# Prompt attention: reordering of the transposed-probability evacuations, the pair-end waits and the first sample-phase weight copies across ScalarE, VectorE and TensorE

A Trainium2 kernel in raw Bass, reviewed for correctness before it was run.

## The reference

~~~python
import math
import jax, jax.numpy as jnp
from jax import lax
import numpy as np
D_MODEL = 1024
BATCH = 1
SEQ = 1024
DEPTH = 1
DEC_BATCH = 8
DEC_SEQ = 8
PAST_LEN = 2048
PAGE_SIZE = 128
N_HEADS = 8
NOPE_DIM = 64
ROPE_DIM = 32
V_HEAD = 64
Q_LORA = 384
KV_LORA = 256
ATTN_WIDTH = N_HEADS * V_HEAD
CONV_CH = 512
CONV_K = 31
IN_WIDTH = Q_LORA + KV_LORA + ROPE_DIM + 2 * CONV_CH
MIX_WIDTH = ATTN_WIDTH + CONV_CH
D_FF = ((8 * D_MODEL // 3 + 255) // 256) * 256
PLE_DIM = 256
ROPE_THETA = 10000.0
Q_BLOCK = 128
EPS = 1e-6
NEG_INF = -1e30
SCALE = 1.0 / math.sqrt(NOPE_DIM + ROPE_DIM)
kernel_name = "hymba_conformer_mla_decoder_step"
F32 = jnp.float32
def rms_norm(x, g):
    xf = x.astype(F32)
    y = xf * lax.rsqrt(jnp.mean(xf * xf, axis=-1, keepdims=True) + EPS)
    return (y * g.astype(F32)).astype(x.dtype)
def layer_norm(x, g, b):
    xf = x.astype(F32)
    mu = jnp.mean(xf, axis=-1, keepdims=True)
    var = jnp.mean(jnp.square(xf - mu), axis=-1, keepdims=True)
    y = (xf - mu) * lax.rsqrt(var + EPS) * g.astype(F32) + b.astype(F32)
    return y.astype(x.dtype)
def rope_tables(pos):
    inv = 1.0 / (ROPE_THETA ** (jnp.arange(0, ROPE_DIM, 2, dtype=F32) / ROPE_DIM))
    ang = pos.astype(F32)[:, None] * inv[None, :]
    return jnp.cos(ang), jnp.sin(ang)
def apply_rope(x, cos, sin):
    x1, x2 = jnp.split(x.astype(F32), 2, axis=-1)
    return jnp.concatenate([x1 * cos - x2 * sin, x2 * cos + x1 * sin], axis=-1).astype(x.dtype)
def mixer_inputs(h, pos, lp):
    z = h @ lp["w_in"]
    c_q, c_kv, k_pe, u = jnp.split(z, [Q_LORA, Q_LORA + KV_LORA, Q_LORA + KV_LORA + ROPE_DIM], axis=-1)
    c_q = rms_norm(c_q, lp["q_lora_norm"])
    q = (c_q @ lp["w_uq"]).reshape(*c_q.shape[:-1], N_HEADS, NOPE_DIM + ROPE_DIM)
    cos, sin = rope_tables(pos)
    q_nope = rms_norm(q[..., :NOPE_DIM], lp["q_nope_norm"])
    q_pe = apply_rope(rms_norm(q[..., NOPE_DIM:], lp["q_pe_norm"]), cos[:, None], sin[:, None])
    c_kv = rms_norm(c_kv, lp["kv_norm"])
    k_pe = apply_rope(rms_norm(k_pe, lp["k_pe_norm"]), cos, sin)
    return q_nope, q_pe, c_kv, k_pe, u
def expand_kv(c_kv, lp):
    k_nope = (c_kv @ lp["w_uk"]).reshape(*c_kv.shape[:-1], N_HEADS, NOPE_DIM)
    k_nope = rms_norm(k_nope, lp["k_nope_norm"])
    v = (c_kv @ lp["w_uv"]).reshape(*c_kv.shape[:-1], N_HEADS, V_HEAD)
    return k_nope, v
def attn_scores(q_nope, q_pe, k_nope, k_pe):
    s = jnp.einsum("bqhd,bkhd->bhqk", q_nope, k_nope).astype(F32)
    s = s + jnp.einsum("bqhr,bkr->bhqk", q_pe, k_pe).astype(F32)
    return s * SCALE
def attend_prompt(q_nope, q_pe, c_kv, k_pe, lp):
    B, T = q_nope.shape[:2]
    k_nope, v = expand_kv(c_kv, lp)
    kpos = jnp.arange(T)
    def block(i):
        s0 = i * Q_BLOCK
        qn = lax.dynamic_slice_in_dim(q_nope, s0, Q_BLOCK, axis=1)
        qp = lax.dynamic_slice_in_dim(q_pe, s0, Q_BLOCK, axis=1)
        sc = attn_scores(qn, qp, k_nope, k_pe)
        qpos = s0 + jnp.arange(Q_BLOCK)
        sc = jnp.where(kpos[None, :] <= qpos[:, None], sc, NEG_INF)
        p = jax.nn.softmax(sc, axis=-1)
        return jnp.einsum("bhqk,bkhd->bqhd", p.astype(v.dtype), v)
    o = lax.map(block, jnp.arange(T // Q_BLOCK))
    return jnp.moveaxis(o, 0, 1).reshape(B, T, ATTN_WIDTH)
def online_update(carry, sc, v):
    m, l, acc = carry
    m_new = jnp.maximum(m, jnp.max(sc, axis=-1))
    alpha = jnp.exp(m - m_new)
    p = jnp.exp(sc - m_new[..., None])
    l = l * alpha + jnp.sum(p, axis=-1)
    acc = acc * alpha[..., None] + jnp.einsum("bhqk,bkhd->bhqd", p, v.astype(F32))
    return (m_new, l, acc)
def attend_sample(q_nope, q_pe, c_kv, k_pe, cache_ckv, cache_kpe, page_table, layer, lp):
    Bd, Tq = q_nope.shape[:2]
    init = (jnp.full((Bd, N_HEADS, Tq), NEG_INF, F32),
            jnp.zeros((Bd, N_HEADS, Tq), F32),
            jnp.zeros((Bd, N_HEADS, Tq, V_HEAD), F32))
    def page_step(carry, pages):
        ckv = cache_ckv[layer, pages]
        kpe = cache_kpe[layer, pages]
        k_nope, v = expand_kv(ckv.astype(q_nope.dtype), lp)
        sc = attn_scores(q_nope, q_pe, k_nope, kpe.astype(q_pe.dtype))
        return online_update(carry, sc, v), None
    carry, _ = lax.scan(page_step, init, page_table.T)
    k_nope, v = expand_kv(c_kv, lp)
    sc = attn_scores(q_nope, q_pe, k_nope, k_pe)
    idx = jnp.arange(Tq)
    sc = jnp.where(idx[None, :] <= idx[:, None], sc, NEG_INF)
    m, l, acc = online_update(carry, sc, v)
    o = (acc / l[..., None]).astype(q_nope.dtype)
    return jnp.transpose(o, (0, 2, 1, 3)).reshape(Bd, Tq, ATTN_WIDTH)
def conv_mixer(u, conv_state, lp):
    a, g = jnp.split(u, 2, axis=-1)
    glu = a * jax.nn.sigmoid(g)
    xc = jnp.concatenate([conv_state.astype(glu.dtype), glu], axis=1)
    y = lax.conv_general_dilated(xc, lp["conv_w"][:, None, :].astype(glu.dtype), (1,), "VALID",
                                 dimension_numbers=("NWC", "WIO", "NWC"),
                                 feature_group_count=CONV_CH) + lp["conv_b"]
    y = jax.nn.silu(layer_norm(y, lp["conv_ln_g"], lp["conv_ln_b"]))
    return y, xc[:, -(CONV_K - 1):]
def layer_forward(x, pe, pos, conv_state, attend, lp):
    h = rms_norm(x, lp["norm_mix"])
    q_nope, q_pe, c_kv, k_pe, u = mixer_inputs(h, pos, lp)
    attn = attend(q_nope, q_pe, c_kv, k_pe)
    conv, new_conv = conv_mixer(u, conv_state, lp)
    mix = jnp.concatenate([rms_norm(attn, lp["norm_out_attn"]), rms_norm(conv, lp["norm_out_conv"])], axis=-1)
    x = x + mix @ lp["w_out"]
    h = rms_norm(x, lp["norm_ffn"])
    x = x + (jax.nn.silu(h @ lp["w_gate"]) * (h @ lp["w_up"])) @ lp["w_down"]
    x = x + jax.nn.sigmoid(rms_norm(x, lp["norm_ple"]) @ lp["w_ple_gate"]) * (pe @ lp["w_ple_proj"])
    return x, c_kv, k_pe, new_conv
def setup_inputs(seed: int = 0) -> dict:
    key = jax.random.key(seed)
    ks = iter(jax.random.split(key, 48))
    def nrm(shape, scale=1.0):
        return jax.random.normal(next(ks), shape, F32) * scale
    def gain(n):
        return 1.0 + nrm((DEPTH, n), 0.05)
    n_pages = PAST_LEN // PAGE_SIZE
    n_used = DEC_BATCH * n_pages
    n_pool = n_used + n_used // 4
    page_table = jax.random.permutation(next(ks), n_pool)[:n_used].reshape(DEC_BATCH, n_pages).astype(jnp.int32)
    return {
        "x_prompt": nrm((BATCH, SEQ, D_MODEL)),
        "x_sample": nrm((DEC_BATCH, DEC_SEQ, D_MODEL)),
        "cache_ckv": nrm((DEPTH, n_pool, PAGE_SIZE, KV_LORA)),
        "cache_kpe": nrm((DEPTH, n_pool, PAGE_SIZE, ROPE_DIM)),
        "state_conv": nrm((DEPTH, DEC_BATCH, CONV_K - 1, CONV_CH), 0.5),
        "page_table": page_table,
        "p_prompt": nrm((DEPTH, BATCH, SEQ, PLE_DIM)),
        "p_sample": nrm((DEPTH, DEC_BATCH, DEC_SEQ, PLE_DIM)),
        "norm_mix": gain(D_MODEL),
        "w_in": nrm((DEPTH, D_MODEL, IN_WIDTH), D_MODEL ** -0.5),
        "q_lora_norm": gain(Q_LORA),
        "w_uq": nrm((DEPTH, Q_LORA, N_HEADS * (NOPE_DIM + ROPE_DIM)), Q_LORA ** -0.5),
        "kv_norm": gain(KV_LORA),
        "w_uk": nrm((DEPTH, KV_LORA, N_HEADS * NOPE_DIM), KV_LORA ** -0.5),
        "w_uv": nrm((DEPTH, KV_LORA, N_HEADS * V_HEAD), KV_LORA ** -0.5),
        "q_nope_norm": gain(NOPE_DIM),
        "k_nope_norm": gain(NOPE_DIM),
        "q_pe_norm": gain(ROPE_DIM),
        "k_pe_norm": gain(ROPE_DIM),
        "conv_w": nrm((DEPTH, CONV_K, CONV_CH), CONV_K ** -0.5),
        "conv_b": nrm((DEPTH, CONV_CH), 0.02),
        "conv_ln_g": gain(CONV_CH),
        "conv_ln_b": nrm((DEPTH, CONV_CH), 0.02),
        "norm_out_attn": gain(ATTN_WIDTH),
        "norm_out_conv": gain(CONV_CH),
        "w_out": nrm((DEPTH, MIX_WIDTH, D_MODEL), MIX_WIDTH ** -0.5),
        "norm_ffn": gain(D_MODEL),
        "w_gate": nrm((DEPTH, D_MODEL, D_FF), D_MODEL ** -0.5),
        "w_up": nrm((DEPTH, D_MODEL, D_FF), D_MODEL ** -0.5),
        "w_down": nrm((DEPTH, D_FF, D_MODEL), D_FF ** -0.5),
        "norm_ple": gain(D_MODEL),
        "w_ple_gate": nrm((DEPTH, D_MODEL, D_MODEL), D_MODEL ** -0.5),
        "w_ple_proj": nrm((DEPTH, PLE_DIM, D_MODEL), PLE_DIM ** -0.5),
    }
def reference(x_prompt, x_sample, cache_ckv, cache_kpe, state_conv, page_table, p_prompt, p_sample,
              norm_mix, w_in, q_lora_norm, w_uq, kv_norm, w_uk, w_uv, q_nope_norm, k_nope_norm,
              q_pe_norm, k_pe_norm, conv_w, conv_b, conv_ln_g, conv_ln_b, norm_out_attn, norm_out_conv,
              w_out, norm_ffn, w_gate, w_up, w_down, norm_ple, w_ple_gate, w_ple_proj):
    B, T = x_prompt.shape[:2]
    Bd, Tq = x_sample.shape[:2]
    pos_prompt = jnp.arange(T)
    pos_sample = PAST_LEN + jnp.arange(Tq)
    zero_conv = jnp.zeros((B, CONV_K - 1, CONV_CH), x_prompt.dtype)
    xp, xs = x_prompt, x_sample
    ckv_p, kpe_p, conv_p, ckv_s, kpe_s, conv_s = [], [], [], [], [], []
    for i in range(DEPTH):
        lp = {
            "norm_mix": norm_mix[i], "w_in": w_in[i], "q_lora_norm": q_lora_norm[i], "w_uq": w_uq[i],
            "kv_norm": kv_norm[i], "w_uk": w_uk[i], "w_uv": w_uv[i], "q_nope_norm": q_nope_norm[i],
            "k_nope_norm": k_nope_norm[i], "q_pe_norm": q_pe_norm[i], "k_pe_norm": k_pe_norm[i],
            "conv_w": conv_w[i], "conv_b": conv_b[i], "conv_ln_g": conv_ln_g[i], "conv_ln_b": conv_ln_b[i],
            "norm_out_attn": norm_out_attn[i], "norm_out_conv": norm_out_conv[i], "w_out": w_out[i],
            "norm_ffn": norm_ffn[i], "w_gate": w_gate[i], "w_up": w_up[i], "w_down": w_down[i],
            "norm_ple": norm_ple[i], "w_ple_gate": w_ple_gate[i], "w_ple_proj": w_ple_proj[i],
        }
        att_p = lambda qn, qp, ckv, kpe, lp=lp: attend_prompt(qn, qp, ckv, kpe, lp)
        att_s = lambda qn, qp, ckv, kpe, lp=lp, i=i: attend_sample(qn, qp, ckv, kpe, cache_ckv, cache_kpe,
                                                                   page_table, i, lp)
        xp, c1, k1, v1 = layer_forward(xp, p_prompt[i], pos_prompt, zero_conv, att_p, lp)
        xs, c2, k2, v2 = layer_forward(xs, p_sample[i], pos_sample, state_conv[i], att_s, lp)
        ckv_p.append(c1); kpe_p.append(k1); conv_p.append(v1)
        ckv_s.append(c2); kpe_s.append(k2); conv_s.append(v2)
    return (xp, xs, jnp.stack(ckv_p), jnp.stack(kpe_p), jnp.stack(conv_p),
            jnp.stack(ckv_s), jnp.stack(kpe_s), jnp.stack(conv_s))
_drawn_inputs = setup_inputs
def setup_inputs(seed=0):
    import zlib
    import numpy as np
    out = dict(_drawn_inputs(seed))
    spreads = {}
    factors = {'q_pe_norm': 6.385,
     'conv_ln_b': 5.203,
     'norm_ple': 8.0,
     'q_nope_norm': 4.556,
     'k_nope_norm': 3.422}
    for name, (base, spread) in spreads.items():
        noise = np.random.default_rng([zlib.crc32(name.encode()), seed]).standard_normal(out[name].shape)
        drawn = base * np.exp(spread * noise) if base else spread * noise
        out[name] = __import__('jax').numpy.asarray(drawn.astype(out[name].dtype))
    for name, factor in factors.items():
        out[name] = (out[name] * factor).astype(out[name].dtype)
    return out
~~~

## The kernel before

This version passed the check below.

Parts that the change does not touch are left out, as marked.

~~~python
from contextlib import ExitStack, contextmanager
import numpy as np
import concourse.bass as bass
from concourse import mybir
P = 128
DM = 1024
SEQ = 1024
NSEQ, TQ = 8, 8
NS = NSEQ * TQ
PAST, PAGE = 2048, 128
NPAGE = PAST // PAGE
NH, DN, DR, DV = 8, 64, 32, 64
DQ = DN + DR
QL, KL = 384, 256
CC, CK = 512, 31
HIST = CK - 1
INW = QL + KL + DR + 2 * CC
DFF = 2816
PLE = 256
EPS = 1e-6
SCALE = 1.0 / float(np.sqrt(np.float32(DN + DR)))
NEG = -1e30
TILES = SEQ // P
NT = TILES + 1
NTOK = SEQ + NS
KC = DM // P
LC = KL // P
CCH = CC // P
HALF = 512
GROUPS = DFF // (2 * P)
KT = DFF // P // 2
DN_PRODUCTS = ["P1", "P6", "P7", "P5", "P4", "P3", "P2"]
DN_SAMPLE = {"P1": 0, "P2": 0, "P3": 1}
DN_STEPS = [step for p in DN_PRODUCTS for k in range(KT) for step in
            [(p, k)] + ([("B12", k)] if p == "P3" and k in (0, 2, 4, 6, 8) else []) + ([("B12", k + 1)] if p == "P3" and k == KT - 2 else [])]
DN_LEFT = {"P1": 0, "P2": 1, "P4": 2, "P5": 3, "P6": 4, "P7": 5, "P3": 6}
DN_RIGHT = {"P5": 0, "P7": 1, "P4": 2, "P6": 3}
DN_PLAIN = {"P1": (0, 0), "B12": (0, 1), "P2": (1, 0), "P3": (1, 1)}
DN_BANKS = {p: ((6, 7, 2, 5), (3, 4, 1, 0))[i % 2] for i, p in enumerate(DN_PRODUCTS)}
DN_S_BANK = {"P1": 0, "P3": 6, "P2": 3}
DN_ADDS = {"P1": [(0, 0), (0, 1), (1, 0), (1, 1)], "P6": [(0, 1), (1, 0), (1, 1)], "P7": [(1, 0), (1, 1)], "P5": [(0, 1), (1, 1)],
           "P4": [(1, 0)], "P3": [(0, 1)], "P2": [(0, 0)]}
DN_TILES = [(p, t) for p in DN_PRODUCTS for t in (["s"] if p in DN_SAMPLE else []) + list(range(4))]
DN_EVAC = {tile: i + 1 for i, tile in enumerate(DN_TILES)}
DN_DONE = {tile: i + 1 for i, tile in enumerate(tile for tile in DN_TILES if tile[1] != 3)}
DN_RING, DN_LEAD = 6, 3
STEPS = TILES * NH // 2
SPLITS = [(0, -1), (0, 1), (1, -1), (1, 1), (0, 0), (1, 0)]
SPLIT_FOR = {(1, 0): 2, (0, 0): 5, (1, 1): 4, (0, 1): 6}
PART_PAGES = (0, 4, 8)
STAT_PAGES = ((0, 4), (4, 8), (8, 12), (12, 14), (14, 16))
NSTAT = len(STAT_PAGES)
FIRST_TAP_PAGES = (0, 1, 2, 4, 6, 8, 9, 10, 14)
TAP_PAGES = (4, 6, 8, 9, 9, 9, 10, 13, 14)
PART_LOADS = (4 * 16, (4 + NPAGE) * 16, 8 * 16)
HT = 64
NHT = NTOK // HT
PAIRS = DFF // P
TH = NTOK // 2
TC = TH // 2
KH = KC // 2
GATE_LOADS = 64
SUM_PARTS = {"a": (0, 224), "b": (224, 352), "c": (352, 480), "d": (480, TH)}
PARTS = {"A": (0, TC), "B": (TC, TH)}
PRODUCTS = ["P1", "P2", "P6", "P5", "P7", "P3", "P4"]
NP = len(PRODUCTS)
LEFT = {"P1": "A11", "P6": "S2", "P2": "A12", "P5": "S1", "P7": "S3", "P3": "S4", "P4": "A22"}
RIGHT = {"P1": "B11", "P6": "T2", "P2": "B21", "P5": "T1", "P7": "T3", "P3": "B22", "P4": "T4"}
PRODUCT_BANK = {"P1": 0, "P2": 2, "P6": 4, "P5": 6, "P7": 0, "P3": 2, "P4": 4}
FIRST_PRODUCTS = [(0, "P1"), (0, "P2"), (1, "P1"), (1, "P2"), (0, "P3"), (0, "P6"), (0, "P5"), (0, "P7"), (0, "P4"),
                  (1, "P6"), (1, "P5"), (1, "P7"), (1, "P3"), (1, "P4")]
FIRST_LEFT = [(0, "A11"), (0, "A12"), (0, "S2"), (1, "A11"), (1, "A12"), (0, "S4"), (0, "S1"), (0, "S3"), (0, "A22"),
              (1, "S2"), (1, "S1"), (1, "S3"), (1, "S4"), (1, "A22")]
FIRST_RESULTS = [(0, "C11"), (1, "C11"), (0, "U2"), (0, "V5"), (0, "C22"), (0, "U3"), (0, "C12"), (0, "C21"),
                 (1, "U2"), (1, "V5"), (1, "C22"), (1, "U3"), (1, "C12"), (1, "C21")]
RESULTS = ["C11", "U2", "V5", "C22", "U3", "C12", "C21"]
FIRST_SUMS = [(0, "S3"), (0, "S1"), (0, "S2"), (0, "S4"), (1, "S3"), (1, "S1"), (1, "S2"), (1, "S4")]
HIGH_B = ["B11A", "B11B", "B21A", "B21B", "B22A", "T2A", "B22B", "T2B", "T1A", "T1B", "T3A", "T3B", "T4A", "T4B"]
B_DVE = ["low B11A", "low B11B", "low B21A", "T1a", "T2a", "low B21B", "T1b", "T3a", "T2b", "T3b", "T4a",
         "T1c", "T2c", "T3c", "low B22A", "T1d", "T2d", "T3d", "low B22B", "T4b", "low T2A", "T4c", "T4d", "low T2B",
         "low T1A", "low T1B", "low T3A", "low T3B", "low T4A", "low T4B"]
LATW = QL + KL + DR
LAT = QL // P + LC
ZCOLS = ((0, QL), (QL, KL + DR))
GBLOCKS = [(0, 256), (256, 384), (640, 448)]
GTILES = [2, 5, NT]
UNITS = [(0, 0), (1, 0), (0, 1), (1, 1), (0, 2), (1, 2), (2, 0), (2, 1), (2, 2), (3, 0), (3, 1), (3, 2)]
NU = len(UNITS)
YQ = NSEQ // 4
QC = NH // 2 * TQ
CW = NH // 2 * DN + 2 * QC
WO_ORDER = [0, 1, 6, 7, 2, 3, 4, 5]
W_ORDER = ["gw0g", "gw0a", "gw1", "wl0", "wl1", "wl2", "wl3", "gw2", "gw3", "wq", "wk", "wv", "cw"] + [f"cq{b}" for b in range(NSEQ)] + [f"wo{k}" for k in WO_ORDER]
CHUNK_AFTER = [1, 4, 6]
SEQ_TILES = [TILES] + list(range(TILES))
OUT_TILES = [7, 6, 0, 1, 2, 3, 4, 5, TILES]
PLE_TILES = [2, 3, 4, 5, 0, 1, 6, TILES, 7]
WO_PAGE = dict(zip(WO_ORDER, (3, 4, 8, 9, 9, 13, 14)))
# ... lines 99 to 101 left out
ALU = mybir.AluOpType
ACT = mybir.ActivationFunctionType
AXX = mybir.AxisListType.X
COLS = {}
# ... lines 106 to 108 left out
NCOL = sum(k for _, k in COLS.values())
# ... lines 110 to 124 left out
def build(nc, A, O):
    ctx = ExitStack()
    with ctx:
        ctx.enter_context(nc.allow_non_contiguous_dma("weights by slices, gains broadcast"))
        def sb(name, shape, dt=F32):
            return ctx.enter_context(nc.sbuf_tensor(name, shape, dt))
        def sem(name):
            return ctx.enter_context(nc.semaphore(name))
# ... lines 133 to 137 left out
        def late(name, at, n, dt):
            with ExitStack() as places:
                if at:
                    places.enter_context(nc.sbuf_tensor(name + "_before", [P, at], F32))
                w = places.enter_context(nc.sbuf_tensor(name, [P, n], dt))
# ... lines 143 to 156 left out
        with nc.sbuf_tensor("prob_s", [P, 2, 512], F32) as prob_s:
# ... lines 158 to 171 left out
        with nc.sbuf_tensor("wo_hi7", [P, DM], F32R) as wo_hi7:
            pass
        w_uk = sb("w_uk", [P, LC, NH * DN])
        with nc.sbuf_tensor("wo_hi6", [P, DM], F32R) as wo_hi6:
# ... lines 176 to 178 left out
        with nc.sbuf_tensor("arena", [P, arena_cols], F32) as arena:
            pass
        def window(name, at, shape, dt):
            n = int(np.prod(shape))
            with ExitStack() as places:
                if at:
                    places.enter_context(nc.sbuf_tensor(name + "_before", [P, at], F32))
                w = places.enter_context(nc.sbuf_tensor(name, [P, n], dt))
# ... lines 187 to 216 left out
        R = Region(0)
# ... lines 218 to 221 left out
        R = Region(0)
# ... lines 223 to 225 left out
        R = Region(lo_at)
# ... lines 227 to 229 left out
        R = Region(scr_at)
# ... lines 231 to 237 left out
        R = Region(scr_at)
        tap_rows = R.take(CC)[0:CK, :]
        gain_rows = R.take(P)[0:NCOL, :]
        R = Region(y0_at)
# ... lines 242 to 246 left out
        R = Region(shared_end)
# ... lines 248 to 266 left out
        R = Region(ring_at)
# ... lines 268 to 273 left out
        R = Region(shared_end)
        mix_tok = R.take(NT, 2 * CC)
        attn_tok, conv_tok = mix_tok[:, :, 0:CC], mix_tok[:, :, CC:2 * CC]
        V = conv_tok
# ... lines 278 to 283 left out
        R = Region(b_keep_end - 2 * CC)
# ... lines 285 to 288 left out
        R = Region(b_keep_end)
# ... lines 290 to 293 left out
        R = Region(0)
# ... lines 295 to 300 left out
        R = Region(b_keep_end)
# ... lines 302 to 329 left out
        R = Region(lo_at + TILES * NH * P)
# ... lines 331 to 335 left out
        R = Region(s_self_end)
        k_hi = [[R.take_split(f"k_hi1{hp}", SEQ) for hp in range(2)]]
        q_hi = [[[Region(spare[2 * hp + a]).take_split(f"q_hi1{hp}{a}", 512) for a in range(2)] for hp in range(2)]]
        R = Region(cw_end)
# ... lines 340 to 342 left out
        R = Region(0)
        x2 = R.take(NT, DM)
        assert R.at <= s_low_end
        R = Region(NT * DM)
# ... lines 347 to 351 left out
        R = Region(w_out_end)
# ... lines 353 to 364 left out
        F = {}
# ... lines 366 to 368 left out
        R = Region(h_end)
# ... lines 370 to 373 left out
        R = Region(cw_end)
# ... lines 375 to 379 left out
        R = Region(kpe_end - NPAGE * DR)
        conv_n = R.take(CC)
        ln_b = R.take(CC)
        R = Region(cw_end - CC)
# ... lines 384 to 421 left out
        act_mid = nc.dram_tensor("act_mid", (KT, 7, P, HALF), F32).ap()
        act_s_mid = nc.dram_tensor("act_s_mid", (KT, 2, P, NS), F32).ap()
        wt_mid = nc.dram_tensor("wt_mid", (KT, 4, P, HALF), F32).ap()
        x_mid = nc.dram_tensor("x_mid", (P, 4, DM), F32).ap()
        SLOT = [OUT_TILES.index(t) for t in range(NT)]
        R = Region(s_low_end)
# ... lines 428 to 436 left out
        R = Region(b_keep_end + 3 * N2)
        sg = R.take(DM)
        R = Region(h_end)
        y_out = [R.take(DM), R.take(DM)]
        R = Region(act_at)
# ... lines 442 to 445 left out
        ps = ctx.enter_context(nc.psum_tensor("ps", [P, 8, 512], F32))
        S = {}
# ... lines 448 to 465 left out
        def wide_count(k):
            return k + 1 + k // 2 + 1
        def long_count(k):
            return k + 1 + (k + 1) // 2
        def s_view(g, k):
# ... lines 471 to 501 left out
        KPE_AT = CW - QC
# ... lines 503 to 537 left out
        OUT = (2, 6)
# ... lines 539 to 575 left out
        SLOT_PAGES = [PART_LOADS[i % 3] * (NSEQ // 2) + (16 if i % 3 == 2 else 0) for i in range(DN_RING)]
        PP_BANK = [4] + [2] * (NT - 1)
        X_BANK = [0, 4] + [0] * (NT - 2)
        CONST_BANK, GOUT_BANK, CT_BANK, QT_BANK, Q_BANK, K_BANK, V_BANK, KT_BANK = 6, 6, 6, 0, 2, 4, 5, 6
        Z_BANK = [4 - 2 * (t % 2) for t in range(TILES)] + [0]
        GLU_BANK = [2 + 2 * (j % 3) for j in range(NU)]
# ... lines 582 to 1001 left out
        def _(act):
# ... lines 1003 to 1150 left out
                nc.scalar.activation(dst, src, ACT.Copy).then_inc(s_("kT_ready"), 1)
            for i in range(NT):
                square_qk(i)
                copy_qk(i)
                if i == 0:
                    high_kv(wv_hi_r, w_uv)
                    high_c(NT - 1)
                if i >= 1:
                    act.wait_ge(s_("qkv_done"), QKV(i, 3))
                    nc.scalar.activation(V[:, SEQ_TILES[i], :], ps[:, V_BANK, :], ACT.Copy).then_inc(s_("v_ready"), 1)
                    kT_copy(i - 1)
            act.wait_ge(s_("abs_done"), 1)
            nc.scalar.activation(w_ukT, ps[0:DN, 2:6, :].rearrange("p a (h c) -> p (a h) c", c=KL), ACT.Copy).then_inc(s_("abs_ready"), 1)
            kT_copy(NT - 1)
            nc.scalar.activation(unit_out[:, 1:2], ident[0:1, 0:1], ACT.Exp)
            act.wait_ge(s_("qT_ready"), NT)
            def high_qk(c, p):
                hp, a = SPLITS[p]
                h = 2 * c + hp
                if a < 0:
                    v, raw = k_hi[(c + 1) % 2][hp][1], kT[:, h, :, :]
                else:
                    v, raw = q_hi[(c + 1) % 2][hp][a][1], qT[:, h, 4 * a:4 * a + 4, :]
                nc.scalar.activation(v[0:DQ, :], raw.rearrange("p t n -> p (t n)"), ACT.Copy).then_inc(s_("qk_high"), 1)
            def expo(g, k):
                c, _, i, hp = unit_of(g, k)
                cols = (i + 1) * P
                act.wait_ge(s_("nmax_ready"), seq_of(g, k) + 1)
                if k >= 2:
                    act.wait_ge(s_("pt_done"), turned(g, k - 2))
                nc.scalar.activation(prob_of(g, k)[:, 0:cols], s_view(g, k)[:, 0:cols],
                                     ACT.Exp, bias=nmax_of(g, k), accum_out=st(sum_at(c, g, i, hp))).then_inc(s_("prob_ready"), 1)
            def out_copy(n):
                act.wait_ge(s_("out_done"), 4 * (n // 2) + (1, 3)[n % 2])
                nc.scalar.activation(oT, ps[:, 7 - n % 2, :], ACT.Copy).then_inc(s_("oT_ready"), 1)
            def long_copy(k):
                _, _, i, hp = unit_of(1, k)
                act.wait_ge(s_("pt_done"), turned(1, k))
                nc.scalar.activation(pT_long(hp, i), ps[:, 6, 0:(i - 3) * P].rearrange("p (j c) -> p j c", c=P), ACT.Copy).then_inc(s_("ptB_ready"), 1)
            def short_act(k):
                c, _, i, hp = unit_of(0, k)
                act.wait_ge(s_("pt_done"), turned(0, k))
                nc.scalar.activation(pT_short(c, hp, i), ps[:, 7, 0:(i + 1) * P].rearrange("p (j c) -> p j c", c=P), ACT.Copy).then_inc(s_("ptB_ready"), 1)
            def pair_out(c):
                out_copy(2 * c)
                if c + 2 < NH // 2:
                    for p in range(6):
                        high_qk(c + 2, p)
                out_copy(2 * c + 1)
            expo(1, 0)
            expo(1, 1)
            expo(0, 0)
            act.wait_ge(s_("abs_done"), 3)
            nc.scalar.activation(q_abs, ps[:, 5:5 + LC, :].rearrange("p a (h n) -> p a h n", h=NH), ACT.Copy).then_inc(s_("abs_ready"), 1)
            for k in range(STEPS):
                if k >= 1 and k % TILES == 0:
                    pair_out(k // TILES - 1)
                if k + 1 < STEPS:
                    expo(0, k + 1)
                if k % 2 == 1:
                    short_act(k)
                long_copy(k)
                if k + 2 < STEPS:
                    expo(1, k + 2)
                if k < 6:
                    high_qk(1, k)
            pair_out(NH // 2 - 1)
            nc.scalar.activation(cw_hi_r[:, :, :, QC:CW - QC], w_uk[:, :, :].rearrange("p k (a n) -> p k a n", a=2), ACT.Copy).then_inc(s_("w_high"), 1)
            def high_q(b):
                out = cw_hi_r[:, :, :, Q_COLS(b)].rearrange("p k a (h q) -> p (k a) h q", q=TQ)
                nc.scalar.activation(out, q_abs[:, :, :, b * TQ:(b + 1) * TQ].rearrange("p k (a h) q -> p (k a) h q", a=2), ACT.Copy).then_inc(s_("w_high"), 1)
            high_q(0)
            high_q(1)
            def soft_exp(b, s):
                act.wait_ge(s_("s_shift"), b + 1)
                nc.scalar.activation(p_tok, s_tok[s], ACT.Exp).then_inc(s_("ptok_ready"), 1)
            def high_pair(p):
                act.wait_ge(s_("ctr_done"), p + 1)
                if p >= 2:
                    act.wait_ge(s_("k_done"), 2 * p - 2)
                nc.scalar.activation(pT_hi_r[p % 2], ps[:, PT_BANK + p % 2, :].rearrange("p (a c) -> p a c", c=P), ACT.Copy).then_inc(s_("ctr_ready"), 1)
            def page_square(b, g):
                n, (kc, qc) = NPAGE * b + g, OUT_COLS(b)
                bank = K0 + 2 * (n % 2)
                act.wait_ge(s_("k_done"), n + 1)
                if n >= 2:
                    act.wait_ge(s_("ksum_done"), n - 1)
                if b >= 1:
                    act.wait_ge(s_("sc_used"), 4 * (b - 1) + g // 4 + 1)
                nc.scalar.activation(ksq[n % 2].rearrange("p (a n) -> p a n", a=2), ps[:, bank:bank + 2, kc], ACT.Square)
                nc.scalar.activation(s_raw[:, g, :].rearrange("p (a n) -> p a n", a=2), ps[:, bank:bank + 2, qc], ACT.Copy).then_inc(s_("ksq_ready"), 1)
            def kpe_copy(b, q):
                act.wait_ge(s_("kpT_done"), 4 * b + q + 1)
                nc.scalar.activation(kpeT, ps[:, KPE_BANK(b, q), KPE_AT:KPE_AT + P], ACT.Copy).then_inc(s_("kpT_ready"), 1)
            def high_wo(k):
                act.wait_ge(s_("out_proj_loaded"), 16)
                if k == 4:
                    act.wait_ge(s_("pv_s_done"), NSEQ - 1)
                if k == 5:
                    act.wait_ge(s_("k_done"), NPAGE * NSEQ)
                nc.scalar.activation(wo_hi_r[k], w_out[:, k, :], ACT.Copy, scale=gcol[:, COLS["norm_out_attn"][0] + k:COLS["norm_out_attn"][0] + k + 1])\
                    .then_inc(s_("w_high"), 1)
            def high_m(i, half):
                r = rows_of(OUT_TILES[i])
                if half == 0:
                    act.wait_ge(s_("m_xT"), i + 1)
                if half == 1 and i >= 1:
                    act.wait_ge(s_("c_wout_done"), i)
                k = slice(4 * half, 4 * half + 4)
                nc.scalar.activation(m_hi_r[:, k, 0:r], ps[:, M_BANK(i) + half, :].rearrange("p (k c) -> p k c", c=P)[:, :, 0:r], ACT.Copy)\
                    .then_inc(s_("m_high"), 1)
            def centred_square(i):
                t, r = OUT_TILES[i], rows_of(OUT_TILES[i])
                act.wait_ge(s_("centred"), i + 1)
                if i >= 1:
                    act.wait_ge(s_("mix_sumsq"), i)
                nc.scalar.activation(c_scr[i][0:r, :], conv_n[0:r, :], ACT.Square, accum_out=st(24)[0:r]).then_inc(s_("var_sumsq"), 1)
                act.wait_ge(s_("var_sumsq"), i + 1)
                ch.link(nc.scalar.activation(c_scr[i][0:r, :], attn_tok[0:r, t, :], ACT.Square, accum_out=st(16)[0:r]))
            def x2_square(i):
                t, r = OUT_TILES[i], rows_of(OUT_TILES[i])
                act.wait_ge(s_("x2_ready"), i + 1)
                if i >= 1:
                    act.wait_ge(s_("c_xT"), i)
                nt_act(act, "c", i + 1, x2[0:r, t, :], r, 0, xn2)
            def conv_silu(i):
                r = rows_of(OUT_TILES[i])
                act.wait_ge(s_("ln_ready"), i + 1)
                ch.link(nc.scalar.activation(conv_n[0:r, :], conv_n[0:r, :], ACT.Silu))
                nc.scalar.activation(c_scr[i][0:r, :], conv_n[0:r, :], ACT.Square,
                                     accum_out=st(17)[0:r]).then_inc(s_("mix_sumsq"), 1)
            def high_b(name):
                what, part = name[0:-1], name[-1]
# ... lines 1284 to 1516 left out
        def _(dve):
# ... lines 1518 to 1692 left out
                dve.wait_ge(s_("rstd_qk"), 2 * i + 2)
                dve.wait_ge(s_("qk_copied"), 2 * i + 2)
                nc.vector.tensor_tensor(kh[0:n, :, 0:DN], kh[0:n, :, 0:DN], st(172, NH)[0:n].unsqueeze(2).to_broadcast([n, NH, DN]),
                                        ALU.mult).then_inc(s_("qk_ready"), 1)
            def qT_copy(i):
                t, n = SEQ_TILES[i], rows_of(SEQ_TILES[i])
                dve.wait_ge(s_("qkT_done"), 2 * i + 1)
                src = ps[0:DQ, QT_BANK:QT_BANK + 2, :].rearrange("p a (k c) -> p (a k) c", c=P)[:, :, 0:n]
                dst = qT[:, :, t, :] if t < TILES else qT_s[:, :, :]
                nc.vector.tensor_scalar(dst, src, gq_col[0:DQ, :], None, ALU.mult).then_inc(s_("qT_ready"), 1)
            dve.wait_ge(s_("z_done"), NT)
            sums_q(0)
            sums_k(0)
            low_kv(wv_hi, wv_lo_r, w_uv, "wv")
            low_c(NT - 1)
            sum_sample(NT - 3)
            for i in range(NT):
                if i >= 1:
                    qT_copy(i - 1)
                    sum_sample(NT - 3 + i)
                scale_q(i)
                if i + 1 < NT:
                    sums_q(i + 1)
                scale_k(i)
                if i + 1 < NT:
                    sums_k(i + 1)
            qT_copy(NT - 1)
            sum_sample(4 * CCH - 1)
            dve.wait_ge(s_("abs_done"), 2)
            nc.vector.tensor_tensor(s_self[0:NS, :, :, :].rearrange("p h b q -> p h (b q)"),
                                    ps[0:NS, 2, :].rearrange("p (h n) -> p h n", h=NH),
                                    self_mask[:, :].unsqueeze(1).to_broadcast([NS, NH, NS]), ALU.add).then_inc(s_("self_ready"), 1)
            dve.wait_ge(s_("self_ready"), 1)
            def row_max(g, k):
                dve.wait_ge(s_("scores_done"), seq_of(g, k) + 1)
                nc.vector.tensor_reduce(nmax_of(g, k), s_view(g, k)[:, 0:(unit_of(g, k)[2] + 1) * P], AXX, ALU.max, negate=True)\
                    .then_inc(s_("nmax_ready"), 1)
            def out_rows(n):
                c, g = n // 2, n % 2
                sums = st(sum_at(c, g), 8)
                dve.wait_ge(s_("out_done"), 4 * c + 2 * g + 2)
                ch.link(nc.vector.reciprocal(sums, sums))
                nc.vector.tensor_tensor(attn_tok[:, 4 * g:4 * g + 4, c * P:(c + 1) * P].rearrange("p t (h d) -> p t h d", d=DV),
                                        ps[:, 7, :].rearrange("p (t h d) -> p t h d", h=2, d=DV),
                                        sums.rearrange("p (t h) -> p t h", h=2).unsqueeze(3).to_broadcast([P, 4, 2, DV]),
                                        ALU.mult).then_inc(s_("o_evac"), 1)
            def wide_copy(k):
                _, _, i, hp = unit_of(1, k)
                dve.wait_ge(s_("ptA_done"), k + 1)
                nc.vector.tensor_copy(pT_wide(hp, i), ps[:, 5, :].rearrange("p (j c) -> p j c", c=P)).then_inc(s_("ptA_ready"), 1)
            def short_dve(k):
                c, _, i, hp = unit_of(0, k)
                dve.wait_ge(s_("pt_done"), turned(0, k))
                nc.vector.tensor_copy(pT_short(c, hp, i), ps[:, 7, 0:(i + 1) * P].rearrange("p (j c) -> p j c", c=P)).then_inc(s_("ptA_ready"), 1)
            row_max(1, 0)
            row_max(1, 1)
            row_max(0, 0)
            for k in range(STEPS):
                first = k >= 1 and k % TILES == 0
                if k % TILES > 0:
                    wide_copy(k - 1)
                if first:
                    taps(3)
                    out_rows(2 * (k // TILES) - 2)
                if k + 1 < STEPS:
                    row_max(0, k + 1)
                if first:
                    out_rows(2 * (k // TILES) - 1)
                if k % TILES == TILES - 2:
                    short_dve(k)
                if k % TILES == TILES - 1:
                    wide_copy(k)
                if k + 2 < STEPS:
                    row_max(1, k + 2)
                if k % 2 == 0 and k % TILES < TILES - 2:
                    short_dve(k)
            taps(5)
            out_rows(NH - 2)
            taps(2)
            out_rows(NH - 1)
            def max_three(b, s):
                dve.wait_ge(s_("sc_used"), 4 * b + 3)
                ch.link(nc.vector.tensor_reduce(m_three, s_tok[s][:, 0:12, :].rearrange("p g n -> p n g"), AXX, ALU.max))
            def col_max(b, s):
                ch.link(nc.vector.tensor_reduce(m_part, s_tok[s][:, 12:NPAGE + 1, :].rearrange("p g n -> p n g"), AXX, ALU.max))
                nc.vector.tensor_tensor(m_part, m_three, m_part, ALU.max).then_inc(s_("mpart_ready"), 1)
            def row_of_max(b, s):
                dve.wait_ge(s_("max_done"), 2 * b + 1)
                ch.link(nc.vector.reduce_max(st(107)[0:NS], ps[0:NS, O_BANK, 0:P], AXX))
                nc.vector.tensor_copy(m_row[0:NS, :], st(107)[0:NS].to_broadcast([NS, P])).then_inc(s_("mrow_ready"), 1)
            def shift(b, s):
                dve.wait_ge(s_("max_done"), 2 * b + 2)
                nc.vector.tensor_tensor(s_tok[s], s_tok[s], ps[:, O_BANK, P:P + NS].unsqueeze(1).to_broadcast([P, NPAGE + 1, NS]),
                                        ALU.subtract).then_inc(s_("s_shift"), 1)
            def out_lat(b, s):
                dve.wait_ge(s_("pv_s_done"), b + 1)
                ch.link(nc.vector.tensor_copy(st(102), ps[:, O_BANK, KL:KL + 1]))
                nc.vector.tensor_copy(st(103)[0:NS], st(102)[NS:P])
                ch.link(nc.vector.tensor_copy(st(103)[NS:P], st(102)[0:NS]))
                ch.link(nc.vector.tensor_tensor(st(104), st(102), st(103), ALU.add))
                ch.link(nc.vector.reciprocal(st(105), st(104)))
                nc.vector.tensor_scalar(o_lat, ps[:, O_BANK, 0:KL], st(105), None, ALU.mult).then_inc(s_("olat_ready"), 1)
            def out_latT(b, s):
                dve.wait_ge(s_("olT_done"), b + 1)
                for c in range(LC):
                    last = nc.vector.tensor_copy(oT_lat[:, c, :, bass.ds(b, 1), :].rearrange("p h a q -> p (h a) q"),
                                                 ps[:, O_BANK, c * NS:(c + 1) * NS].rearrange("p (h q) -> p h q", q=TQ))
                last.then_inc(s_("olT_ready"), 1)
            def quad(b, s, q):
                dve.wait_ge(s_("rstdk_ready"), NSTAT * b + (q + 1 if q < 3 else NSTAT))
                dve.wait_ge(s_("sc_done"), 4 * b + q + 1)
                ch.link(nc.vector.tensor_tensor(s_part, s_raw[:, 4 * q:4 * q + 4, :].rearrange("p g (h q) -> p g h q", q=TQ),
                                                rstd_k[:, 4 * q:4 * q + 4, :].unsqueeze(3).to_broadcast([P, 4, NH, TQ]), ALU.mult))
                nc.vector.tensor_tensor(s_tok[s][:, 4 * q:4 * q + 4, :], s_part.rearrange("p g h q -> p g (h q)"),
                                        ps[:, PE_BANK, 0:4 * NS].rearrange("p (g n) -> p g n", n=NS), ALU.add).then_inc(s_("sc_used"), 1)
            def last_quad(b, s):
                quad(b, s, 3)
                ch.link(nc.vector.tensor_copy(s_tok[s][:, NPAGE, :].rearrange("p (h q) -> p h q", q=TQ),
                                              s_self[:, :, bass.ds(b, 1), :].rearrange("p h a q -> p (h a) q")))
                dve.wait_ge(s_("sc_used"), 4 * b + 4)
                col_max(b, s)
            def low_pair(p):
                dve.wait_ge(s_("ctr_ready"), p + 1)
                nc.vector.tensor_tensor(pT_lo_r[p % 2], ps[:, PT_BANK + p % 2, :].rearrange("p (a c) -> p a c", c=P), pT_hi[p % 2], ALU.subtract).then_inc(s_("clo_ready"), 1)
            def low_wo(k):
                dve.wait_ge(s_("w_high"), W_HIGH(f"wo{k}"))
                nc.vector.scalar_tensor_tensor(wo_lo_r[:, k, :], w_out[:, k, :], gcol[:, COLS["norm_out_attn"][0] + k:COLS["norm_out_attn"][0] + k + 1],
                                               wo_hi_r[k].bitcast(F32), ALU.mult, ALU.subtract).then_inc(s_("w_low_dve"), 1)
            def low_m(i, half):
                r = rows_of(OUT_TILES[i])
# ... lines 1823 to 2295 left out
        def _(pe):
# ... lines 2297 to 2495 left out
                    else:
                        q = (q_hi[(c + 1) % 2][hp][g][1][0:DQ, (i % 4) * P:(i % 4 + 1) * P], qT_lo_r[h][0:DQ, i * P:(i + 1) * P])
                        kh_r = k_hi[(c + 1) % 2][hp][1][0:DQ, a * P:b * P]
                        mm(out, q[0], kh_r, start=True, stop=False)
                        mm(out, q[0], kT_lo_r[h][0:DQ, a * P:b * P], start=False, stop=False)
                        last = mm(out, q[1], kh_r, start=False, stop=b <= i)
                    if b > i:
                        last = mm(s_view(g, k)[:, i * P:(i + 1) * P], ident_r, causal_r, start=False, stop=True)
                last.then_inc(s_("scores_done"), 1)
            def wide_T(k):
                c, s, i, hp = unit_of(1, k)
                pe.wait_ge(s_("prob_ready"), seq_of(1, k) + 1)
                if k >= 1:
                    pe.wait_ge(s_("ptA_ready"), wide_count(k - 1))
                    pe.wait_ge(s_("ptB_ready"), long_count(k - 1))
                if s == 0 and c >= 1:
                    pe.wait_ge(s_("oT_ready"), 2 * c)
                for j in range(i + 1):
                    last = tr(ps[:, 5 + j // 4, (j % 4) * P:(j % 4 + 1) * P], prob_of(1, k)[:, j * P:(j + 1) * P], ident[:, :])
                    if j == 3:
                        last.then_inc(s_("ptA_done"), 1)
                last.then_inc(s_("pt_done"), 1)
            def short_T(k):
                c, s, i, hp = unit_of(0, k)
                pe.wait_ge(s_("prob_ready"), seq_of(0, k) + 1)
                if s == 0 and c >= 1:
                    pe.wait_ge(s_("o_evac"), 2 * c)
                elif k >= 1:
                    short_wait(k - 1)
                for j in range(i + 1):
                    last = tr(ps[:, 7, j * P:(j + 1) * P], prob_of(0, k)[:, j * P:(j + 1) * P], ident[:, :])
                last.then_inc(s_("pt_done"), 1)
            def short_wait(k):
                if k % 2 == 0:
                    pe.wait_ge(s_("ptA_ready"), k + k // 2 + 1)
                else:
                    pe.wait_ge(s_("ptB_ready"), k + (k + 1) // 2)
            def weigh(c, g, blocks):
                for j in blocks:
                    at = max(j - 4 * g, 0) * P
                    for hp in range(2):
                        h = 2 * c + hp
                        last = mm(ps[hp * DV:(hp + 1) * DV, 7 - g, at:512], V[:, j, h * DV:(h + 1) * DV], pT_row(c, hp, g, j),
                                  start=(j == 0), stop=(j == 4 * g + 3))
                if j == 4 * g + 3:
                    last.then_inc(s_("out_done"), 1)
            def out_T(n):
                pe.wait_ge(s_("oT_ready"), n + 1)
                if n % 2 == 1:
                    pe.wait_ge(s_("o_evac"), n)
                for k in range(4):
                    last = tr(ps[:, 7, k * P:(k + 1) * P], oT[:, k * P:(k + 1) * P], ident[:, :])
                last.then_inc(s_("out_done"), 1)
            def pair_end(c):
                k = TILES * c + TILES - 1
                short_wait(k - 1)
                short_wait(k)
                weigh(c, 0, range(4))
                pe.wait_ge(s_("ptA_ready"), wide_count(k))
                pe.wait_ge(s_("ptB_ready"), long_count(k))
                weigh(c, 1, range(4))
                out_T(2 * c)
                weigh(c, 1, range(4, 8))
            pe.wait_ge(s_("self_place"), 3)
            scores(1, 0)
            pe.wait_ge(s_("self_ready"), 1)
            scores(1, 1)
            scores(0, 0)
            for h in range(NH):
                for k in range(LC):
                    last = mm(ps[:, 5 + k, h * NS:(h + 1) * NS], w_ukT[:, h, k * P:(k + 1) * P], qT_s[0:DN, h, :], start=True, stop=True)
            last.then_inc(s_("abs_done"), 1)
            for k in range(STEPS):
                if k + 1 < STEPS:
                    scores(0, k + 1)
                if k >= 1 and k % TILES == 0:
                    out_T(2 * (k // TILES) - 1)
                if k + 2 < STEPS and k % TILES < TILES - 1:
                    scores(1, k + 2)
                if k == 0:
                    pe.wait_ge(s_("abs_ready"), 2)
                    wide_T(k)
                    short_T(k)
                else:
                    short_T(k)
                    wide_T(k)
                if k % TILES == TILES - 1:
                    if k + 2 < STEPS:
                        scores(1, k + 2)
                    pair_end(k // TILES)
            def pair_T(p):
                b, g = 2 * p // NPAGE, 2 * p % NPAGE
                s = b % 2
                if g in PART_PAGES:
                    part = PART_PAGES.index(g)
                    pe.wait_ge(s_(f"slot_loaded{3 * s + part}"), PART_LOADS[part] * (b // 2 + 1) + (16 if part == 2 else 0))
                if p >= 2:
                    pe.wait_ge(s_("clo_ready"), p - 1)
                for j in range(2):
                    for k in range(LC):
                        last = tr(ps[:, PT_BANK + p % 2, (j * LC + k) * P:(j * LC + k + 1) * P], pages[s][:, g + j, k * P:(k + 1) * P], ident[:, :])
                last.then_inc(s_("ctr_done"), 1)
            def kpe_T(b, q):
                out = ps[:, KPE_BANK(b, q), KPE_AT:KPE_AT + P]
                tr(out, kpe[b % 2][:, 4 * q:4 * q + 4, :].rearrange("p g r -> p (g r)"), ident[:, :]).then_inc(s_("kpT_done"), 1)
            def page_K(b, g):
                n = NPAGE * b + g
                if g == 0:
                    pe.wait_ge(s_("w_low_pool"), 5 + b + 1)
                if n == 0:
                    pe.wait_ge(s_("o_evac"), NH)
                if n == 1:
                    pe.wait_ge(s_("yT_ready"), 2)
                pe.wait_ge(s_("clo_ready"), n // 2 + 1)
                if n >= 2:
                    pe.wait_ge(s_("ksq_ready"), n - 1)
                if g % 4 == 1 and n >= 4:
                    kpe_T(b if g > 1 else b - 1, g // 4 - 1 if g > 1 else 3)
                for a in range(2):
                    for k in range(LC):
                        c, w = n % 2 * LC + k, W_COLS(b)
                        last = split_mm(ps[:, K0 + 2 * (n % 2) + a, 0:CW - QC], (pT_hi_r[n // 2 % 2][:, c, :], pT_lo_r[n // 2 % 2][:, c, :]),
# ... lines 2618 to 2905 left out
_INS = ["x_prompt", "x_sample", "cache_ckv", "cache_kpe", "state_conv", "page_table", "p_prompt", "p_sample",
# ... lines 2907 to 2909 left out
_OUTS = [(1, SEQ, DM), (NSEQ, TQ, DM), (1, 1, SEQ, KL), (1, 1, SEQ, DR), (1, 1, HIST, CC),
         (1, NSEQ, TQ, KL), (1, NSEQ, TQ, DR), (1, NSEQ, HIST, CC)]
def rope_rows():
    pos = np.concatenate([np.arange(SEQ), np.tile(PAST + np.arange(TQ), NSEQ)]).astype(np.float32)
# ... lines 2914 to 2916 left out
def kernel(**inputs):
# ... lines 2918 to 2923 left out
    for name in _INS:
        a = _np.ascontiguousarray(inputs[name])
        arrays[f"in_{name}"] = a
        args[name] = nc.dram_tensor(f"in_{name}", a.shape, _mybir.dt.from_np(a.dtype), kind="ExternalInput").ap()
    arrays["in_rope"] = rope_rows()
    args["rope"] = nc.dram_tensor("in_rope", arrays["in_rope"].shape, _mybir.dt.float32, kind="ExternalInput").ap()
    outs = [nc.dram_tensor(f"out_{i}", shape, _mybir.dt.float32, kind="ExternalOutput").ap() for i, shape in enumerate(_OUTS)]
# ... lines 2931 to 2934 left out
~~~

## The change

The change shortens the stall at the end of each head pair in the prompt attention. ScalarE evacuates the last short transpose one step earlier, and VectorE evacuates the step-6 wide transpose as soon as it exists. TensorE starts the long-row value product on the key blocks that VectorE copied, and waits for ScalarE's copy only before the key blocks that come from it. After the last step, ScalarE splits the sample-phase weights before it drains the final pair's outputs, so that work fills the wait.

~~~diff
--- before.py
+++ after.py
@@ -1206,22 +1206,24 @@
                 if k >= 1 and k % TILES == 0:
                     pair_out(k // TILES - 1)
                 if k + 1 < STEPS:
                     expo(0, k + 1)
-                if k % 2 == 1:
+                if k % 2 == 1 and k % TILES < TILES - 1:
                     short_act(k)
                 long_copy(k)
+                if k % TILES == TILES - 2:
+                    short_act(k + 1)
                 if k + 2 < STEPS:
                     expo(1, k + 2)
                 if k < 6:
                     high_qk(1, k)
-            pair_out(NH // 2 - 1)
             nc.scalar.activation(cw_hi_r[:, :, :, QC:CW - QC], w_uk[:, :, :].rearrange("p k (a n) -> p k a n", a=2), ACT.Copy).then_inc(s_("w_high"), 1)
             def high_q(b):
                 out = cw_hi_r[:, :, :, Q_COLS(b)].rearrange("p k a (h q) -> p (k a) h q", q=TQ)
                 nc.scalar.activation(out, q_abs[:, :, :, b * TQ:(b + 1) * TQ].rearrange("p k (a h) q -> p (k a) h q", a=2), ACT.Copy).then_inc(s_("w_high"), 1)
             high_q(0)
             high_q(1)
+            pair_out(NH // 2 - 1)
             def soft_exp(b, s):
                 act.wait_ge(s_("s_shift"), b + 1)
                 nc.scalar.activation(p_tok, s_tok[s], ACT.Exp).then_inc(s_("ptok_ready"), 1)
             def high_pair(p):
@@ -1748,9 +1750,9 @@
             row_max(1, 1)
             row_max(0, 0)
             for k in range(STEPS):
                 first = k >= 1 and k % TILES == 0
-                if k % TILES > 0:
+                if 0 < k % TILES < TILES - 1:
                     wide_copy(k - 1)
                 if first:
                     taps(3)
                     out_rows(2 * (k // TILES) - 2)
@@ -1759,9 +1761,9 @@
                 if first:
                     out_rows(2 * (k // TILES) - 1)
                 if k % TILES == TILES - 2:
                     short_dve(k)
-                if k % TILES == TILES - 1:
+                if k % TILES >= TILES - 2:
                     wide_copy(k)
                 if k + 2 < STEPS:
                     row_max(1, k + 2)
                 if k % 2 == 0 and k % TILES < TILES - 2:
@@ -2551,11 +2553,11 @@
                 short_wait(k - 1)
                 short_wait(k)
                 weigh(c, 0, range(4))
                 pe.wait_ge(s_("ptA_ready"), wide_count(k))
-                pe.wait_ge(s_("ptB_ready"), long_count(k))
                 weigh(c, 1, range(4))
                 out_T(2 * c)
+                pe.wait_ge(s_("ptB_ready"), long_count(k))
                 weigh(c, 1, range(4, 8))
             pe.wait_ge(s_("self_place"), 3)
             scores(1, 0)
             pe.wait_ge(s_("self_ready"), 1)
~~~

## The check

The check is the build for the chip, then a run in the instruction-level simulator with its race detector on. The run must end, and the outputs must be finite and agree with the reference within bounds. The ways it can end:

A. it passes
B. a data race: two accesses to the same memory (SBUF, PSUM or DRAM) that nothing orders, a PSUM bank conflict among them
C. a semaphore race: a wait that different increments can meet, or an increment or clear that is not ordered with a wait and can change what the wait sees
D. deadlock or hang: instructions wait on each other for ever, whether the build finds the cycle, the simulator stops, or the run times out
E. NaN or inf turns up in an output or on the way
F. wrong values: finite, but they differ from the reference by more than the check allows
G. a read of memory that was never written or still holds another tile's data, or an access out of bounds
H. the build refuses the kernel: no space, an operand or instruction that the hardware rules do not allow, or a check of the builder such as low-precision accumulation
I. the chip stops the program with an error

## The review, before the run

**`ptA_ready` (VectorE increments, TensorE waits).** The new order within a pair is short0, wide0, wide1, short2, …, wide5, short6, wide6, wide7. This is the old order: wide6 moves from step 7 to the end of step 6, still after `short_dve(6)`. `wide_count(6)` = 11 and `wide_count(7)` = 12 keep their meaning, and `short_wait(6)` asks for 10, which is `short_dve(6)`. Safe.

**`ptB_ready` (ScalarE increments).** The sequence is L0=1, S1=2, L1=3, L2=4, S3=5, L3=6, L4=7, S5=8, L5=9, L6=10, S7=11, L7=12. The old order gave the same sequence. `short_wait(7)` asks for 11 and `long_count(7)` = 12. At k=31 the short copy is skipped because step 30 already issued it. One engine does all the increments, so no other increment can meet a wait.

**Deadlock.** `short_act(7)` now sits before `expo(1, 8)`. It needs `short_T(7)`, which follows only `scores(0, 8)` in step 7 and needs `expo(0, 7)` and `short_dve(6)`. None of these needs `expo(1, 8)`. VectorE's `wide_copy(6)` needs `wide_T(6)`, which TensorE issues after `scores(1, 8)` and without `row_max(1, 8)`. `out_T(2 * c)` needs `out_copy(2 * c)`, which needs only `weigh(c, 0, …)`. No cycle found.

**`pt_done`, `scores_done`, `nmax_ready`, `prob_ready`.** The order of `scores`, `row_max`, `expo`, `short_T` and `wide_T` is unchanged, so the `turned` and `seq_of` counts hold.

**pT buffers in SBUF.** The moved copies still wait on transposes that TensorE issues after the previous pair's `weigh`, so overwriting is ordered. In `weigh(c, 1, range(4))`, blocks 0 to 3 come from `pT_wide`, which the `ptA_ready` wait covers. `pT_long` is used from block 4, after the moved wait. The SBUF data flow is right.

**PSUM bank 6: the least trusted place.** `wide_T` puts blocks j ≥ 4 in bank 6 (`5 + j // 4`). ScalarE reads them in `long_copy(k)` from `ps[:, 6, 0:(i - 3) * P]`. `weigh(c, 1, …)` writes `ps[hp * DV:(hp + 1) * DV, 7 - g, at:512]`. With g = 1 that is bank 6, and for j < 4 `at` is 0, so all 512 columns on both partition halves are written.

The old `pe.wait_ge(s_("ptB_ready"), long_count(k))` before the first `weigh(c, 1, …)` therefore did two jobs. It made `pT_long` valid, and it made sure bank 6 had been read before it was overwritten. The change moves it below `weigh(c, 1, range(4))` and `out_T(2 * c)`.

The remaining waits for c = 0, k = 7 are:
- `short_wait(6)`: `ptA_ready` ≥ 10, a VectorE copy from bank 7.
- `short_wait(7)`: `ptB_ready` ≥ 11, which is S7. L7 is the twelfth increment, so this stops one short.
- `ptA_ready` ≥ 12: `wide_copy(7)`, VectorE on bank 5. It starts at the `j == 3` increment and depends on nothing ScalarE does after L6.
- `scores(1, 9)` ahead of `pair_end`: its visible role needs at most `expo(1, 7)`, issued in ScalarE step 5.

Nothing shown orders L7's read of bank 6 before TensorE's `start=True` write there. Moving S7 ahead widens the gap, since `short_wait(7)` is now met in step 6. The PSUM page of the Trainium skill says the hardware does not arbitrate such same-bank, same-quadrant accesses but raises a collision. The pattern repeats in all four pairs. Good timing might leave the values right, but a detector that asks for an ordering should report it at the first pair.

**Final `pair_out` move.** `cw_hi_r` is now written before `out_copy(7)` has waited for the last `weigh`. Its placement lies in left-out lines. If it overlays a pT buffer or `V`, that would be a second, later race. `w_high` increments keep their order.

**Shapes, dtypes, numerics.** No operand changes, and the accumulation order over j is the same.

Chances: A 8%, B 84%, C 2%, D 2%, E 0.5%, F 2%, G 0.5%, H 0.5%, I 0.5%.

Forecast: B

## The result

The version failed with a data race.

~~~text
PsumBankConflict: PSUM bank conflict (core 0): PE WRITE(ps) and the earlier Activation READ(ps) both use PSUM bank 6, partitions 0-31, and nothing orders them: the earlier instruction is Activation instruction #197 and engine PE is only synchronized with Activation instructions through #194. Two engines may not access one 2048-byte PSUM bank within the same 32-partition quadrant at the same time, reads included and whether or not their bytes overlap (here partitions 0-127 on Activation and 0-63 on PE): the bank is one single-ported RAM per partition and the hardware does not arbitrate. On trn2 the NEFF runs to completion and NRT reports TRAINIUM_NC_ERROR_TYPE_PSUM_COLLISION (NRT_EXEC_COMPLETED_WITH_ERR, code 1004), a colliding read can return corrupted data and a colliding Activation or DVE write is mostly dropped; measured for every pairing of a PE write, an Activation read or write and a DVE read or write in one block, clean across quadrants and across banks. Order the two with a semaphore wait, or put them on different banks. (neuron-cc's scheduler fences such pairs, in a pass concourse does not run; Tile serializes the accesses to each PSUM bank.)
Prior Instruction I-5240 : ACT Activation wait:S[pt_done]>=16 out=[dt.float32@arena_set+39160:[[50560, 128], [1, 128]]] in=[dt.float32@ps_set+3072:[[4096, 128], [1, 128]], 0, 1, 0] func=ActivationFunctionType.Copy  update:S[ptB_ready]++1
Current Instruction I-12182 :  PE Matmult wait:S[ptA_ready]>=12 out=[dt.float32@ps_set+3072:[[4096, 64], [1, 512]]] in=[dt.float32@arena_set+33400:[[50560, 128], [1, 512]], dt.float32@arena_set+24696:[[50560, 128], [1, 64]]] start_tensor_calc=True stop_tensor_calc=False tile_size=(128, 64) tile_position=(0, 0) 
~~~

## The repair

A later version passed the same check. Against the failing version:

~~~diff
--- before.py
+++ after.py
@@ -2548,21 +2548,21 @@
                 for k in range(4):
                     last = tr(ps[:, 7, k * P:(k + 1) * P], oT[:, k * P:(k + 1) * P], ident[:, :])
                 last.then_inc(s_("out_done"), 1)
             def pair_end(c):
                 k = TILES * c + TILES - 1
                 short_wait(k - 1)
                 short_wait(k)
                 weigh(c, 0, range(4))
                 pe.wait_ge(s_("ptA_ready"), wide_count(k))
+                pe.wait_ge(s_("ptB_ready"), long_count(k))
                 weigh(c, 1, range(4))
                 out_T(2 * c)
-                pe.wait_ge(s_("ptB_ready"), long_count(k))
                 weigh(c, 1, range(4, 8))
             pe.wait_ge(s_("self_place"), 3)
             scores(1, 0)
             pe.wait_ge(s_("self_ready"), 1)
             scores(1, 1)
             scores(0, 0)
             for h in range(NH):
                 for k in range(LC):
                     last = mm(ps[:, 5 + k, h * NS:(h + 1) * NS], w_ukT[:, h, k * P:(k + 1) * P], qT_s[0:DN, h, :], start=True, stop=True)
~~~

## Why

The fault is the place of one wait in `pair_end`. The change moved `pe.wait_ge(s_("ptB_ready"), long_count(k))` from before `weigh(c, 1, range(4))` to after that call and `out_T(2 * c)`.

That wait had two jobs. It made `pT_long` valid for key blocks 4 to 7, and it held TensorE off PSUM bank 6 until ScalarE had read that bank. Below the first `weigh(c, 1, …)` it still does the first job. The second is lost, because `weigh` writes `ps[hp * DV:(hp + 1) * DV, 7 - g, at:512]`, and with g = 1 that is bank 6, with `at` = 0 for j < 4.

The reader is `long_copy(7)`, which copies `ps[:, 6, 0:(i - 3) * P]`. The message fits it:
- Step 0 to step 7 give two `pt_done` increments each, so `pt_done>=16` is the last wide transpose of the first pair.
- `ps_set+3072` is 6 × 512, the start of bank 6.
- 128 columns mean i = 4.

The writer waits `ptA_ready>=12`. That is `wide_count(7)` = 7 + 1 + 3 + 1, so it is the first matmul of `weigh(0, 1, range(4))`. It has 64 output partitions, 512 columns and `start_tensor_calc=True`.

The remaining ScalarE wait in front of it is `short_wait(7)`: `ptB_ready` ≥ 7 + 4 = 11. ScalarE's eleventh increment is `short_act(7)`, and `long_copy(7)` is the twelfth. In the changed loop the ScalarE order is `short_act(7)`, `expo(1, 8)`, `expo(0, 8)`, `long_copy(7)`. Counting one instruction each, that is a distance of three, exactly the tool's #194 and #197.

The `ptA_ready` wait cannot help. It concerns VectorE's copy of bank 5, released by the `j == 3` increment.

The wait inside `out_T(0)` cannot stand in either. `out_copy(0)` follows `long_copy(7)` on ScalarE, so `oT_ready` does cover the read, but only after the `weigh` that collides.

The repair puts the same wait back before `weigh(c, 1, range(4))` and changes nothing else. `long_count(7)` = 7 + 1 + 4 = 12 is the completion of `long_copy(7)`, so the read is over before `weigh(0, 1, range(4))` first writes bank 6. The same order holds for every pair. This is a cure: a real semaphore order replaces a missing one. Its cost is the early start the change wanted for key blocks 0 to 3.

Everything else in the change stays in the repaired version, which passed: the earlier `short_act`, the earlier `wide_copy`, and `pair_out(NH // 2 - 1)` after the weight copies. None of it causes the fault. Moving the wait alone in the old code would also leave only `ptB_ready` ≥ 11 there, which is still `short_act(7)` (not run).

The evidence does not settle whether the two accesses overlapped in simulated time, or whether the output values of the failing version were wrong. It also gives no timings.

## On a chip

Yes, if the two accesses overlap in time: the PSUM page of the Trainium skill says that a TensorE write and a ScalarE read of one bank and quadrant raise `PSUM_COLLISION`, with status 1004, and that colliding reads return wrong data. By the code the bytes overlap too, so a matmul that wins the race replaces the transposed probabilities before `long_copy(7)` has taken them. How often the timing lets that happen is not shown.

## The review in hindsight

The review was right, and named the bank, both instructions and the missing order. The deciding step was to ask what the moved wait protected besides the data it was named for: "did two jobs". It then counted the wait that remained: "`ptB_ready` ≥ 11, which is S7. L7 is the twelfth increment, so this stops one short." The tool's "only synchronized with Activation instructions through #194" is that same count.

One remark is beside the point. "Moving S7 ahead widens the gap" may hold for timing, but the missing order does not depend on it: S7 was the eleventh increment in both versions, and the repaired version keeps it early and passes.

The suspicion about `cw_hi_r` and the final `pair_out` was marked as depending on left-out lines. The repaired version keeps that move and passed, so the check found nothing there.

## What to carry to other kernels

Before moving a wait later, list every buffer it protects, in both directions, for all the instructions it is moved past: the data they read, and the memory they write (in PSUM, the whole bank) while another engine may still be using it. A wait named after a copy's output can guard the copy's source as well. Then count what the waits left in front actually reach on that engine; one increment short is enough to lose the order.
